# A change to a kernel

A Trainium2 kernel in raw Bass. Each change is traced through the code before it is run; then its result is given, and at the end why.

## The inputs

From the reference program:

~~~python
D_MODEL = 1024
BATCH = 1
SEQ = 512
DEPTH = 1
ATTN_HEADS = 8
ATTN_KV_HEADS = 2
ATTN_HEAD_DIM = 64
Q_PER_KV = ATTN_HEADS // ATTN_KV_HEADS
WINDOW = 128
ATTN_BLOCK = WINDOW
ATTN_WIDTH = ATTN_HEADS * ATTN_HEAD_DIM
KV_WIDTH = ATTN_KV_HEADS * ATTN_HEAD_DIM
HGRN_HEADS = 4
HGRN_KEY_DIM = 128
HGRN_VAL_DIM = 128
HGRN_WIDTH = HGRN_HEADS * HGRN_VAL_DIM
HGRN_KEY_WIDTH = HGRN_HEADS * HGRN_KEY_DIM
HGRN_CHUNK = 32
MIX_WIDTH = ATTN_WIDTH + HGRN_WIDTH
IN_SPLITS = [ATTN_WIDTH, KV_WIDTH, KV_WIDTH, HGRN_KEY_WIDTH, HGRN_KEY_WIDTH, HGRN_WIDTH, HGRN_WIDTH]
IN_WIDTH = sum(IN_SPLITS)
N_GROUPS = 4
EXPERTS_PER_GROUP = 8
N_EXPERTS = N_GROUPS * EXPERTS_PER_GROUP
TOP_K = 2
EXPERT_FF = D_MODEL // 4
NORM_EPS = 1e-6
NEG_INF = -1e30
CTX_LEN = 256
GRID_W = 64
SGU_WIDTH = 1024
SGU_GROUPS = 8
SGU_GROUP_DIM = SGU_WIDTH // SGU_GROUPS
CHUNK = 128
TINY_DIM = 64
ATTN_BLOCK_2 = 128
ROPE_BASE = 10000.0
NA_HEADS = 16
NA_HEAD_DIM = 32
NA_WIDTH = NA_HEADS * NA_HEAD_DIM
def setup_inputs(seed=0):
    out = dict(first_inputs(seed))
    for name, value in second_inputs(seed + 1).items():
        if name != "x":
            out[name + "_2"] = value
    return out
def setup_inputs(seed=0):
    import zlib
    import numpy as np
    out = dict(_drawn_inputs(seed))
    spreads = {}
    factors = {'ln1_pre': 2.955,
     'ln1_post': 3.207,
     'ln2_post': 13.303,
     'attn_out_norm': 3.31,
     'hgrn_lb': 8.0,
     'hgrn_out_norm': 3.701,
     'b_router_group': 8.0,
     'b_router_expert': 3.698,
     'b_in_2': 15.474,
     'sgu_ln_b_2': 82.647,
     'na_rpb_2': 29.793,
     'attn_sinks': 8.0,
     'ctx_2': 25.84,
     'b_ada_2': 3.023,
     'sgu_ln_g_2': 9.554,
     'sgu_b_s_2': 9.303,
     'c_ctx_2': 6.795,
     'tiny_w_o_2': 3.37,
     'b_router_2': 3.001}
    for name, (base, spread) in spreads.items():
        noise = np.random.default_rng([zlib.crc32(name.encode()), seed]).standard_normal(out[name].shape)
        drawn = base * np.exp(spread * noise) if base else spread * noise
        out[name] = __import__('jax').numpy.asarray(drawn.astype(out[name].dtype))
    for name, factor in factors.items():
        out[name] = (out[name] * factor).astype(out[name].dtype)
    return out
~~~

## The kernel

This version passes the check below. Parts that the changes do not touch are left out, as marked.

~~~python
import concourse.bass as bass
from concourse import mybir
from contextlib import ExitStack
F32 = mybir.dt.float32
F32R = mybir.dt.float32r
BF16 = mybir.dt.bfloat16
I32 = mybir.dt.int32
U32 = mybir.dt.uint32
ALU = mybir.AluOpType
ACT = mybir.ActivationFunctionType
AXX = mybir.AxisListType.X
EPS = 1e-6
# ... lines 13 to 37 left out
    def up(self, who, *key, by=1):
        self.count[who] = self.count.get(who, 0) + by
        if self.book.counting:
            assert key not in self.at, (self.name, key)
            self.at[key] = (who, self.count[who])
        assert self.at[key] == (who, self.count[who])
        return self.book.sem(f"{self.name}_{who}"), by
    def to(self, *key):
        if self.book.counting:
            return None, 0
        who, value = self.at[key]
        return self.book.sem(f"{self.name}_{who}"), value
# ... lines 50 to 52 left out
    def wait_ge(self, sem, value):
        if sem is not None and self.seen.get(id(sem), 0) < value:
            self.eng.wait_ge(sem, value)
            self.seen[id(sem)] = value
class Slot:
    def __init__(self, ring, at, ap, free, name):
        self.ring, self.at, self.ap, self.free, self.name = ring, at, ap, free, name
    def up(self):
        return self.ring.stage.up(f"slot{self.at}", *self.name, by=16)
# ... lines 62 to 71 left out
    def turn(self, stage, key, out, order=None):
        order = self.order if order is None else order
        at = order.pop(0)
        order.append(at)
        free = [st.to(*key) for st, key in self.until[at]]
        self.until[at] = [(stage, out)]
        self.table[(stage.name, key)] = at
        return Slot(self, at, self.bufs[at], free, (stage.name,) + key)
    def of(self, stage, *key):
        at = self.table.get((stage.name, key), 0) if self.book.counting else self.table[(stage.name, key)]
        return Slot(self, at, self.bufs[at], None, (stage.name,) + key)
def cut(ap, k):
    return ap.rearrange("p (a b) -> p a b", a=k)
def bc(ap, shape):
    return ap.broadcast_to(shape)
def build(nc, a, out):
    ctx = ExitStack()
    with ctx:
# ... lines 90 to 93 left out
        PS = ctx.enter_context(nc.psum_tensor("ps", [128, 4096], F32))[:, :]
        psum = [PS[:, 512 * i:512 * i + 512] for i in range(8)]
        banks = Ring(book, "bank", psum)
        top = [0]
        def mem(n, at=None):
            if at is None:
                at = top[0]
                top[0] += n
            assert at + n <= ARENA
            return A[:, at:at + n]
# ... lines 104 to 109 left out
        X = mem(4096)
# ... lines 111 to 113 left out
        ACC = mem(4096)
        SCR_AT = top[0]
        SCR = mem(4096)
# ... lines 117 to 121 left out
        ident = mem(128)
# ... lines 123 to 137 left out
        small = mem(256)
# ... lines 139 to 144 left out
        ones = mem(128)
# ... lines 146 to 208 left out
        def act_hi(act, w, st, i, q, W, n, need=()):
# ... lines 210 to 241 left out
        def pe_tokm(pe, w, st, i, q, c0, c1, W, H, bias=None, n=2048):
# ... lines 243 to 273 left out
        ADA = [(a["ada1"], MOD1, bada1, 1), (a["ada2"], MOD2, bada2, 2)]
# ... lines 275 to 294 left out
        def pe_ada(pe, w, n):
# ... lines 296 to 300 left out
            for i in range(2):
                s = ring.of(ada, "w", n, i)
                w.wait_ge(*s.landed)
                wv = cut(s.ap, 8)
# ... lines 305 to 328 left out
        def dve_ada(dve, w, n):
            layer, sec, half = PAIRS[n]
            _, MOD, bias, width = ADA[layer]
# ... lines 332 to 337 left out
        def dve_spread(dve, w, st, tag, layer, sec, G, need=()):
# ... lines 339 to 792 left out
        def pe_rows(pe, w, st, i, lhs, out):
            s = ring.of(st, "w", i)
            w.wait_ge(*s.landed)
            wv = cut(s.ap, 8)
# ... lines 797 to 992 left out
        def act_router1(act, w):
            w.wait_ge(*n2.to("g sub"))
            act.activation(g8[:, :, 0:4], g8[:, :, 0:4], ACT.Exp).then_inc(*n2.up("act", "g exp"))
            w.wait_ge(*n2.to("ez"))
            act.activation(ez, ez, ACT.Exp).then_inc(*n2.up("act", "e exp"))
# ... lines 998 to 1000 left out
        TB = [take(256) for _ in range(2)]
# ... lines 1002 to 1065 left out
        def pe_dispatch(pe, w, x, mask):
# ... lines 1067 to 1073 left out
            pe_mm(pe, [(ones, x.mask[:, t, :]) for t in range(4)], b.ap[:, 4 * E:5 * E]).then_inc(*x.st.up("pe", "counts"))
        def dve_ranks(dve, w, x, mask, weights):
            st = x.st
            w.wait_ge(*mask)
            for t in range(4):
                dve.tensor_tensor_scan(x.rank[:, t, :], ones[:, 0:x.E], x.mask[:, t, :], 0.0, ALU.mult, ALU.add).then_inc(
# ... lines 1080 to 1084 left out
            for i in range(3):
                src = x.weights if i == 0 else rest
                if i:
                    w.wait_ge(*st.to("rest", i - 1))
                dve.tensor_copy(x.field[:, :, :, 6 + i], src).then_inc(*st.up("dve", "part", i))
                w.wait_ge(*st.to("part", i))
                if i < 2:
                    dve.tensor_tensor(rest, src, x.field[:, :, :, 6 + i], ALU.subtract).then_inc(*st.up("dve", "rest", i))
# ... lines 1093 to 1104 left out
        def dve_dispatch_rest(dve, w, x):
# ... lines 1106 to 1112 left out
            dve.tensor_tensor_scan(x.ce, ones[:, 0:E], x.nb, 0.0, ALU.mult, ALU.add).then_inc(*st.up("dve", "ce"))
            w.wait_ge(*st.to("ce"))
            dve.tensor_scalar(x.pick, x.ce, eidx[:, 64:65], None, ALU.is_le, ALU.add, accum_out=x.oe).then_inc(*st.up("dve", "oe"))
# ... lines 1116 to 1133 left out
        def pe_whose(pe, w, x):
# ... lines 1135 to 1138 left out
            pe.matmul(b.ap[:, 0:128], bc(x.oe, [128, 128]), ident, start=True, stop=True).then_inc(*x.st.up("pe", "whose"))
# ... lines 1140 to 1164 left out
        def dve_number(dve, w, x, e):
            b, st, n = banks.of(x.st, "ni", e).ap, x.st, x.banks
            w.wait_ge(*st.to("ni", e))
            dve.tensor_reduce(x.got[:, e, :], b[:, 0:9 * n].rearrange("p (f s) -> p f s", s=3), AXX, ALU.add).then_inc(
# ... lines 1169 to 1176 left out
        def pool_gather(pool, w, x, e):
# ... lines 1178 to 1184 left out
            pool.indirect_dma_start(XG[u % NX][p:p + B, :], None, x.H,
                                    bass.IndirectOffsetOnAxis(ap=x.token[0:B, e:e + 1], axis=0),
                                    bounds_check=511, oob_is_err=False).then_inc(*x.st.up(f"xg{u % NX}", "xg", e, by=16))
# ... lines 1188 to 1197 left out
        def act_xrows(act, w, x, u):
# ... lines 1199 to 1201 left out
            act.activation(XB[u % 2][:, 0:512], banks.of(x.st, "xt", u, 0).ap, ACT.Copy).then_inc(*x.st.up("act", "xe", u, 0))
# ... lines 1203 to 1267 left out
        def pe_hidden(pe, w, x, e):
# ... lines 1269 to 1272 left out
            for j in range(x.B // 64):
                z = pe.transpose(b.ap[:, j * 128:(j + 1) * 128], HB[e % 2][:, j * 128:(j + 1) * 128], ident)
# ... lines 1275 to 1281 left out
        def pe_down_half(pe, bs, T, wv, s):
            for j in range(2):
                for h in range(2):
                    c = 64 * (s ^ h)
                    z = pe.matmul(bs[h][c:c + 64, :], T[:, s * 128 + 64 * j:s * 128 + 64 * j + 64],
                                  wv[:, j, h * 512:h * 512 + 512], start=j == 0, stop=j == 1, tile_position=(0, c))
            return z
        def pe_down(pe, w, x, e):
            st = x.st
            s = ring.of(st, "dn", e)
            wv, T = cut(s.ap, 2), TB[e % 2]
            bs = [banks.turn(st, ("d", e, i), ("y", e, i), BY) for i in range(x.banks)]
            for b in bs:
# ... lines 1295 to 1298 left out
            if x.B == 64:
                pe_down_half(pe, [bs[0].ap, bs[0].ap], T, wv, 0).then_inc(*st.up("pe", "d", e))
                return
            aps = [bs[0].ap, bs[1].ap]
            with pe.If(x.reg[e] > 0):
                pe_down_half(pe, aps, T, wv, 1)
            pe_down_half(pe, aps, T, wv, 0).then_inc(*st.up("pe", "d", e))
        def act_down(act, w, x, e):
            if x.B == 128:
# ... lines 1308 to 1311 left out
                act.activation(YB[e % 2][:, 0:512], banks.of(x.st, "d", e, 0).ap, ACT.Copy, scale=x.got[:, e, 2:3]).then_inc(
# ... lines 1313 to 1321 left out
        def pool_out(pool, w, x, e):
            for h in range(x.banks):
                w.wait_ge(*x.st.to("y", e, h))
                w.wait_ge(*x.st.to("row", e))
                pool.indirect_dma_start(x.rows_d, bass.IndirectOffsetOnAxis(ap=x.row[:, e, h:h + 1], axis=0),
                                        YB[e % 2][:, 512 * h:512 * h + 512], None, bounds_check=1024 * x.K - 1,
                                        oob_is_err=False).then_inc(*x.st.up(f"yo{e % 2}{h}", "yo", e, h, by=16))
        BX, BG, BY = [0, 1], [3, 4], [6, 7]
# ... lines 1330 to 1433 left out
        def dve_block(dve, x, up, done):
# ... lines 1435 to 1439 left out
            dve.tensor_reduce(x.seen, x.rank, AXX, ALU.add).then_inc(*up(3))
# ... lines 1441 to 1443 left out
            dve.tensor_reduce(x.one[:, :, 1], x.rank, AXX, ALU.add).then_inc(*up(5))
# ... lines 1445 to 1447 left out
            dve.tensor_reduce(x.one[:, :, 2], x.rank, AXX, ALU.add).then_inc(*up(7))
# ... lines 1449 to 1489 left out
        def pe_further(pe, w, x, L):
# ... lines 1491 to 1494 left out
            sp_, sa, sv = L.sem("pe"), L.sem("act"), L.sem("dve")
            XV = cut(XB[0], 8)[:, :, 0:x.B]
            c0, c1, c2 = cut(slots[0], 4), cut(slots[1], 4), cut(slots[2], 2)
            T = TB[0]
            with pe.If(n > 0):
                with pe.Fori(0, n) as i:
                    loop_turn(pe, L, i)
                    pe.wait_ge(L.sem("xg"), i * 16 + 16)
                    for q in range(2):
                        for c in range(4):
                            k = 4 * q + c
                            z = pe.transpose(psum[q][:, c * 128:(c + 1) * 128], XG[0][:, k * 128:(k + 1) * 128], ident)
                        z.then_inc(sp_, 1)
                    for q, c in ((0, c0), (1, c1)):
                        pe.wait_ge(L.sem(f"w{q}"), i * 16 + 17)
                        if q == 0:
                            pe.wait_ge(sa, i * L.KA + (LXE0 + 1))
                        else:
                            pe.wait_ge(sv, i * L.KV + (LXE1 + 1))
                        for k in range(4 * q, 4 * q + 4):
                            if x.B == 128:
                                z = pe.matmul(psum[3], XV[:, k, :], c[:, k % 4, :], start=k == 0, stop=k == 7)
                            else:
                                for j in range(2):
                                    z = pe.matmul(psum[3][64 * j:64 * j + 64, 0:256], XV[:, k, :],
                                                  c[:, k % 4, :][:, j * 256:j * 256 + 256], start=k == 0, stop=k == 7,
                                                  tile_position=(0, 64 * j))
# ... lines 1522 to 1525 left out
                    for j in range(x.B // 64):
                        z = pe.transpose(psum[5][:, j * 128:(j + 1) * 128], HB[0][:, j * 128:(j + 1) * 128], ident)
                    z.then_inc(sp_, 1)
                    pe.wait_ge(L.sem("w2"), i * 16 + 17)
                    pe.wait_ge(sv, i * L.KV + (LHTE + 1))
                    if x.B == 128:
                        for s in range(2):
                            for j in range(2):
                                for h in range(2):
                                    c = 64 * (s ^ h)
                                    z = pe.matmul(psum[6 + h][c:c + 64, :], T[:, j * 128 + 64 * s:j * 128 + 64 * s + 64],
                                                  c2[:, j, h * 512:h * 512 + 512], start=j == 0, stop=j == 1,
                                                  tile_position=(0, c))
                        z.then_inc(sp_, 1)
                    else:
                        for j in range(2):
                            for h in range(2):
                                z = pe.matmul(psum[6][64 * h:64 * h + 64, :], T[:, 64 * j:64 * j + 64],
                                              c2[:, j, h * 512:h * 512 + 512], start=j == 0, stop=j == 1,
                                              tile_position=(0, 64 * h))
# ... lines 1546 to 1553 left out
        def act_further(act, w, x, L):
# ... lines 1555 to 1557 left out
            sp_, sa, sv, so = L.sem("pe"), L.sem("act"), L.sem("dve"), L.sem("out")
            g, _, hv = loop_views(x)
            with act.If(n > 0):
                with act.Fori(0, n) as i:
                    loop_turn(act, L, i)
                    act.wait_ge(sp_, i * L.KP + (LXT[1] + 1))
                    act.activation(XB[0][:, 0:512], psum[0], ACT.Copy).then_inc(sa, 1)
                    act.wait_ge(sp_, i * L.KP + (LG1 + 1))
                    act.activation(hv, g, ACT.Silu).then_inc(sa, 1)
                    if x.B == 128:
# ... lines 1568 to 1570 left out
                        act.activation(YB[0][:, 0:512], psum[6], ACT.Copy, scale=x.now_s[:, 0:1]).then_inc(sa, 1)
            loop_over(act, L, n)
        def dve_further(dve, w, x, L):
# ... lines 1574 to 1577 left out
            sp_, sa, sv, so = L.sem("pe"), L.sem("act"), L.sem("dve"), L.sem("out")
            _, u, hv = loop_views(x)
            with dve.If(n > 0):
                with dve.Fori(0, n) as i:
# ... lines 1582 to 1588 left out
                    dve.wait_ge(sa, i * L.KA + (LSILU + 1))
# ... lines 1590 to 1659 left out
        def sp_combine(sp, w, x, st, bufs):
            n, parts = min(x.K, 4) * 1024, max(1, x.K // 4)
            rows = x.rows_d.rearrange("(t p q) d -> t p (q d)", t=4, p=128)
            for i in range(4 * parts):
# ... lines 1664 to 1666 left out
                sp.dma_start(bufs[i % len(bufs)], rows[t, :, q * n:(q + 1) * n]).then_inc(
                    *st.up(f"rows{i % len(bufs)}", "rows", i, by=16))
# ... lines 1669 to 1722 left out
        UT = cut(take(4096), 8)
# ... lines 1724 to 1731 left out
        BIN_AT = at
# ... lines 1733 to 1737 left out
        free_at = at
# ... lines 1739 to 1742 left out
        TO = take(256)
        NQ = cut(ACC[:, 0:2048], 4)
        NK = cut(ACC[:, 2048:4096], 4)
        NV_AT = BIN_AT + 512
        NV = [SCR[:, 512 * i:512 * i + 512] for i in range(4)] + [mem(512, NV_AT + 512 * i) for i in range(4)]
        VTT = [mem(1024, free_at + 1024 * i) for i in range(2)]
        BV = small[:, 56:60]
        NKC = cut(SCR[:, 2048:3072], 4)
        NVC = cut(SCR[:, 3072:4096], 2)
        L2 = ("late", 6)
        RS = 32 ** -0.5
        BQ, BK = small[:, 48:52], small[:, 52:56]
        def act_l2(act, w):
            w.wait_ge(*ca.to("x", 3))
            act.dma_start(CXT, a["ctx"].rearrange("(t p) d -> p t d", p=128)).then_inc(*l2.up("ctx", "ctx", by=16))
# ... lines 1758 to 1767 left out
            for i, (dst, src) in enumerate(late):
                act.dma_start(dst, src).then_inc(*l2.up("late", "late", i, by=16))
# ... lines 1770 to 1772 left out
        def dve_l2(dve, w):
            dve_scale_cols(dve, w, nx, "G", 1, 1, 0, nmix, G2)
            dve_scale_cols(dve, w, nx, "Gc", 1, 1, 1, nmix, G2c)
            dve.tensor_scalar(BQ, binc[:, 8:12], RS, None, ALU.mult).then_inc(*l2.up("dve", "bq"))
# ... lines 1777 to 1784 left out
        w2 = stage("w2")
        win2 = a["win2"]
        SRC2 = [win2[4 + i] for i in range(4)] + [win2[8][:, 0:1536]] + [win2[i] for i in range(4)]
        SRC2 += [win2[9 + i] for i in range(6)] + [win2[15 + i // 2 + 4 * (i % 2)] for i in range(8)]
        CTX2 = (4, 11, 12, 13, 14)
        NBIAS = [BIN[0:1, 1216 + i * 256:1216 + (i + 1) * 256] for i in range(2)]
        def width2(i):
            return 1536 if i == 4 else 2048
        def sp_w2(sp, w):
# ... lines 1794 to 1803 stand in the diff
                s = ring.turn(w2, ("up", name, i), ("up", name, i, 1))
                for f in s.free:
                    w.wait_ge(*f)
                sp.dma_start(s.ap[:, 0:n], src[i]).then_inc(*s.up())
        def act_hi2(act, w, i):
            for q in range(2):
                act_hi(act, w, w2, i, q, W2S, width2(i))
        def dve_lo2(dve, w, i):
            for q in range(2):
# ... lines 1813 to 1816 left out
        def pe_w2_tokm(pe, w, i, m, bias):
            for q in range(2):
                pe_tokm(pe, w, w2, i, q, 0, m, W2S, HP2, bias, width2(i)).then_inc(*w2.up("pe", "mm", i, q))
        def pe_ctx_tokm(pe, w, i, c0, c1, bias):
            s = ring.of(w2, "w", i)
            w.wait_ge(*s.landed)
            wv = cut(s.ap[:, 0:width2(i)], 8)
# ... lines 1824 to 1827 left out
            for tt in range(2):
                z = pe_mm(pe, [(HC[:, k, tt * 128:(tt + 1) * 128], wv[:, k, c0:c1]) for k in range(8)] + [(ones[0:1, :], bias)],
                          b.ap[:, tt * m:(tt + 1) * m])
            z.then_inc(*w2.up("pe", "ctx", i))
        def pe_ctx_feat(pe, w, i):
            s = ring.of(w2, "w", i)
            w.wait_ge(*s.landed)
            wv = cut(s.ap, 8)
            for j in range(2):
# ... lines 1837 to 1839 left out
                pe_mm(pe, [(wv[:, k, j * 128:(j + 1) * 128], HC[:, k, :]) for k in range(8)], b.ap[:, 0:256]).then_inc(
                    *w2.up("pe", *(("ctx", i) if j else ("ctx0", i))))
        def pe_v(pe, w):
# ... lines 1843 to 1850 left out
            wv = cut(s.ap[:, 0:1536], 8)
# ... lines 1852 to 1854 left out
            pe_mm(pe, [(wv[:, k, 64:128], HC[:, k, :]) for k in range(8)], b.ap[0:64, 0:256]).then_inc(*w2.up("pe", "ctx0", 4))
            pe_ctx_tokm(pe, w, 4, 128, 192, BIN[0:1, 1152:1216])
        def act_v(act, w):
# ... lines 1858 to 1868 left out
            act.activation(TKC[0:64, :], banks.of(w2, "ck", 4).ap[0:64, 0:256], ACT.Identity, bias=binc[0:64, 45:46]).then_inc(
# ... lines 1870 to 1906 left out
        s1, mu, s2, r2 = (small[:, 4 * i:4 * i + 4] for i in range(4))
# ... lines 1908 to 1910 left out
        def act_u(act, w):
            for i in range(5, 9):
                act_hi2(act, w, i + 1)
                w.wait_ge(*w2.to("mm", i, 1))
                for j in range(2):
                    c = 2 * (i - 5) + j
                    act.activation(UT[:, c, :], banks.of(w2, "f", i, j).ap, ACT.Gelu, bias=binc[:, c:c + 1]).then_inc(
# ... lines 1918 to 1922 left out
        def dve_u(dve, w):
            for i in range(5, 9):
                dve_lo2(dve, w, i + 1)
                if i == 5:
                    w.wait_ge(*w2.to("tout", 3, 1))
                    for t in range(4):
                        dve.tensor_reduce(s1[:, t:t + 1], VN[:, t, :], AXX, ALU.add).then_inc(*lnst.up("dve", "sum", t))
# ... lines 1930 to 1948 left out
        stat = [small[:, 64 + 4 * i:68 + 4 * i] for i in range(3)]
        WST = JUNK
        TS, TT_, TO_ = [0, 1, 2, 3], [4, 5, 6], [7]
        def pe_ta_ready(pe, w):
            for q in range(2):
# ... lines 1954 to 1957 left out
                for t in range(4):
                    z = pe.transpose(b.ap[0:64, t * 128:(t + 1) * 128], RO[q][:, t * 64:(t + 1) * 64], ident)
                z.then_inc(*ta.up("pe", "q", q))
            for half in range(2):
# ... lines 1962 to 1965 left out
                for g in range(4):
                    z = pe.transpose(b.ap[:, g * 128:(g + 1) * 128], WSQ[:, 4 * half + g, :], ident)
                z.then_inc(*ta.up("pe", "ws", half))
        def pe_ta(pe, w):
# ... lines 1970 to 1974 left out
            for i in range(6):
# ... lines 1976 to 1982 left out
                if 1 <= i <= 4:
# ... lines 1984 to 1987 left out
                    w.wait_ge(*ta.to("exp", k))
                    for c in range(6):
                        bb = b1 if c < 4 else b2
                        z = pe.transpose(bb.ap[:, c % 4 * 128:(c % 4 + 1) * 128], PBUF[k % 3][:, c * 128:(c + 1) * 128], ident)
# ... lines 1992 to 2005 left out
            for t in range(4):
                z = pe.transpose(b.ap[0:64, t * 128:(t + 1) * 128], TO[:, t * 64:(t + 1) * 64], ident)
            z.then_inc(*ta.up("pe", "tot"))
        def act_ta(act, w):
            w.wait_ge(*lnst.to("vn", 3))
            for half in range(2):
                w.wait_ge(*ta.to("ws", half))
                act.activation(WST[:, half * 512:(half + 1) * 512], banks.of(ta, "ws", half).ap, ACT.Copy).then_inc(
                    *ta.up("act", "wst", half))
            for i in range(5):
                if i < 4:
# ... lines 2017 to 2022 left out
                    act.activation(P[:, 512:768], banks.of(ta, "s2", i).ap[:, 0:256], ACT.Copy, scale=0.125).then_inc(
                        *ta.up("act", "e2", i))
                    w.wait_ge(*ta.to("neg", i))
                    act.activation(P, P, ACT.Exp, bias=st[:, 1:2], accum_out=st[:, 2:3]).then_inc(*ta.up("act", "exp", i))
                if i >= 1:
# ... lines 2028 to 2031 left out
                    act.activation(PTB[k % 2][:, 0:4, :], cut(banks.of(ta, "t1", k).ap, 4), ACT.Copy).then_inc(*ta.up("act", "pt1", k))
        def dve_ta(dve, w):
# ... lines 2034 to 2036 left out
            for i in range(6):
                if i < 4:
                    P, st = PBUF[i % 3], stat[i % 3]
                    if i >= 3:
                        w.wait_ge(*ta.to("t", i - 3))
                        w.wait_ge(*ta.to("exp", i - 3))
# ... lines 2043 to 2046 left out
                    dve.tensor_reduce(st[:, 0:1], P, AXX, ALU.max).then_inc(*ta.up("dve", "max", i))
# ... lines 2048 to 2055 left out
                if i >= 2:
                    k = i - 2
                    st = stat[k % 3]
                    w.wait_ge(*ta.to("exp", k))
                    dve.reciprocal(st[:, 3:4], st[:, 2:3]).then_inc(*ta.up("dve", "inv", k))
                    w.wait_ge(*ta.to("inv", k))
                    w.wait_ge(*ta.to("o", k))
                    dve.tensor_scalar(TO[:, k * 64:(k + 1) * 64], banks.of(ta, "o", k).ap[:, 0:64], st[:, 3:4], None,
# ... lines 2064 to 2066 left out
        sg = stage("sg")
        def pe_sg(pe, w):
            for g in range(8):
                b = banks.turn(sg, ("mm", g), ("oa", g))
# ... lines 2071 to 2074 left out
                cols = slice(g * 128, (g + 1) * 128)
                pe.matmul(cut(b.ap, 4), ones[0:1, :], bc(BSR[0:1, cols].unsqueeze(1), [1, 4, 128]), start=True, stop=False,
                          skip_group_check=True)
                for n in range(4):
                    pe.matmul(b.ap[:, n * 128:(n + 1) * 128], VN[:, n, cols], WST[:, cols], start=False, stop=False,
                              skip_group_check=True)
                w.wait_ge(*ta.to("totT"))
                pe.matmul(b.ap, TWO[0:64, cols], TQ[0:64, :], start=False, stop=True, skip_group_check=True).then_inc(
                    *sg.up("pe", "mm", g))
        def dve_sg(dve, w):
            w.wait_ge(*w2.to("out", 8, 1))
            for g in range(8):
                w.wait_ge(*sg.to("mm", g))
                dve.tensor_tensor(UT[:, g, :], UT[:, g, :], banks.of(sg, "mm", g).ap, ALU.mult).then_inc(*sg.up("dve", "oa", g))
# ... lines 2089 to 2100 left out
        def pe_v_bias(pe, w):
# ... lines 2102 to 2105 left out
            for c in range(4):
                z = pe.matmul(b.ap[:, c:c + 1], BIN[0:1, 1216 + 128 * c:1344 + 128 * c], ones[0:1, 0:1], start=True, stop=True)
            z.then_inc(*w2.up("pe", "bv"))
        def pe_v_turn(pe, w, c):
# ... lines 2110 to 2114 left out
            for n in range(8):
                o = (b0, b1)[n // 4].ap[:, 128 * (n % 4):128 * (n % 4) + 128]
                z = pe.transpose(o, VTT[c % 2][:, 128 * n:128 * n + 128], ident)
            z.then_inc(*w2.up("pe", "vt", c))
        def act_v_tiles(act, w, c):
            i, j = 13 + c // 2, c % 2
            src = rows_of(banks.of(w2, "f", i, j).ap)
            if c == 0:
                w.wait_ge(*sg.to("oa", 7))
# ... lines 2124 to 2127 left out
            act.activation(out[:, 0:4:3], src.rearrange("p k (n m) -> p n k m", n=2), ACT.Identity, bias=BV[:, c:c + 1]).then_inc(
                *w2.up("act", "vtile", c))
            for n in (1, 2):
                act.activation(out[:, n], window(banks.of(w2, "f", i, j).ap, n), ACT.Identity, bias=BV[:, c:c + 1]).then_inc(
                    *w2.up("act", *(("vtile1", c) if n == 1 else ("out", i, j))))
        def act_v_turned(act, w, c):
            w.wait_ge(*w2.to("vt", c))
            act.activation(cut(SCR[:, 0:2048], 4)[:, :, 128 * c:128 * c + 128], cut(banks.of(w2, "va", c).ap, 4),
                           ACT.Copy).then_inc(*w2.up("act", "nva", c))
        def act_qkv(act, w):
            w.wait_ge(*sg.to("mm", 7))
            w.wait_ge(*l2.to("bk"))
            for i in range(9, 15):
                act_hi2(act, w, i + 1)
                w.wait_ge(*w2.to("mm", i, 1))
                if i >= 13:
                    for j in range(2):
                        act_v_tiles(act, w, 2 * (i - 13) + j)
                    continue
# ... lines 2147 to 2154 stand in the diff
                                       bias=binc[:, 12 + c:13 + c]).then_inc(*w2.up("act", "out", i, j))
                if i >= 11:
                    for j in range(2):
                        c = (2 * (i - 9) + j) % 4
                        w.wait_ge(*w2.to(*(("ctx", i) if j else ("ctx0", i))))
                        act.activation(NKC[:, c, :], banks.of(w2, "ck", i, j).ap[:, 0:256], ACT.Identity, scale=-1.0,
                                       bias=BK[:, c:c + 1]).then_inc(
                            *w2.up("act", "ckout", i, j))
        def dve_qkv(dve, w):
            w.wait_ge(*sg.to("mm", 7))
            for i in range(9, 15):
# ... lines 2166 to 2169 left out
                if i < 13:
                    continue
                c = slice((i - 13) * 256, (i - 12) * 256)
                w.wait_ge(*w2.to("ctx", i))
                dve.tensor_copy(NVC[:, :, c], cut(banks.of(w2, "cv", i).ap, 2)).then_inc(*w2.up("dve", "cvout", i))
            for c in range(4):
                w.wait_ge(*w2.to("vt", c))
                dve.tensor_copy(cut(mem(2048, NV_AT), 4)[:, :, 128 * c:128 * c + 128],
                                cut(banks.of(w2, "vb", c).ap, 4)).then_inc(*w2.up("dve", "nvb", c))
        na = stage("na")
# ... lines 2180 to 2327 stand in the diff
                pe_w2_feat(pe, w, 16 + 2 * i)
                sa, sb = ring.of(w2, "up", "a", i), ring.of(w2, "up", "b", i)
# ... lines 2330 to 2336 stand in the diff
                        w.wait_ge(*s.landed)
                        w.wait_ge(*need)
                        pe_mm(pe, [(wv[:, k, js], R(k)) for k in range(n)], b.ap).then_inc(*w2.up("pe", "up", name, i, j))
        def act_gates(act, w):
            w.wait_ge(*na.to("least", 4 * NU - 1))
            for i in range(4):
                act_hi2(act, w, 16 + 2 * i)
                if i < 3:
                    act_hi2(act, w, 17 + 2 * i)
                for j in range(2):
                    c = 2 * i + j
                    for q in range(2):
# ... lines 2349 to 2351 left out
                        act.activation(SG[q], banks.of(w2, "f", 15 + 2 * i + q, j).ap, ACT.Sigmoid,
                                       bias=binc[:, 16 + 8 * q + c:17 + 8 * q + c]).then_inc(
                            *w2.up("act", "out", 15 + 2 * i + q, j))
        def dve_gates(dve, w):
            for i in range(4):
# ... lines 2357 to 2359 left out
                for j in range(2):
# ... lines 2361 to 2367 left out
                    w.wait_ge(*na.to("o", NU - 1))
                    dve.tensor_tensor(MT[:, c, :], SG[0], SG[1], ALU.add).then_inc(*w2.up("dve", "mt", c))
        v2, n3 = stage("v2"), stage("n3")
        GMX, GFF = (mem(1024, free_at + 1024 * n) for n in range(2))
# ... lines 2372 to 2397 left out
        def dve_v2(dve, w):
            w.wait_ge(*na.to("o", NU - 1))
# ... lines 2400 to 2431 left out
            dve.tensor_tensor(mk, mk, sc, ALU.mult).then_inc(*n3.up("dve", "scores"))
            w.wait_ge(*n3.to("scores"))
            dve.tensor_reduce(ws, mk, AXX, ALU.add).then_inc(*n3.up("dve", "total"))
            w.wait_ge(*n3.to("total"))
            dve.reciprocal(ws, ws).then_inc(*n3.up("dve", "inv"))
            w.wait_ge(*n3.to("inv"))
# ... lines 2438 to 2447 left out
        def sp_sh(sp, w):
            for q, (src, out_) in enumerate(zip(SH, (("gu", 1, 0), ("gu", 1, 1), ("d", 3, 1)))):
# ... lines 2450 to 2452 left out
                sp.dma_start(s.ap, src).then_inc(*s.up())
            ring.order.remove(s.at)
        def pe_sh_gate(pe, w, j, q):
# ... lines 2456 to 2461 left out
            wv = cut(s.ap, 8)
            pe_mm(pe, [(wv[:, k, j * 128:(j + 1) * 128], ht3[:, k, :]) for k in range(8)], b.ap).then_inc(
# ... lines 2464 to 2516 left out
        ssx, rx = small[:, 0:4], small[:, 4:8]
        def sp_xb(sp, w):
            def more(e):
                if e == 1:
                    for i, at_ in enumerate((8, 6, 7)):
# ... lines 2522 to 2527 left out
            for t in range(4):
                w.wait_ge(*cb.to("out", t))
                sp.dma_start(ov[:, t, :], x3[:, t, :]).then_inc(*cb.up("stored", "stored", t, by=16))
# ... lines 2531 to 2535 left out
        def act_xb(act, w):
            act_experts(act, w, xb)
            act_further(act, w, xb, fb)
            act.dma_start(FN, row("final_g")).then_inc(*cb.up("fn", "fn", by=16))
            for t in range(4):
# ... lines 2541 to 2543 left out
                act.activation(YB[0], x3[:, t, :], ACT.Square, accum_out=ssx[:, t:t + 1]).then_inc(*cb.up("act", "sq", t))
# ... lines 2545 to 2649 left out
            dve_u(dve, w)
            dve_ta(dve, w)
            dve_sg(dve, w)
            dve_qkv(dve, w)
            dve_na(dve, w)
            dve_gates(dve, w)
            dve_v2(dve, w)
            dve_sh(dve, w)
            dve_xb(dve, w)
# ... lines 2659 to 2664 stand in the diff
            ring.order[:] = range(NS)
            sp_first(sp, w)
            for n in range(4):
                sp_ada(sp, w, n)
            sp_win1(sp, w)
            sp_at1(sp, w)
            sp_wo(sp, w)
            sp_xa(sp, w)
            sp_w2(sp, w)
# ... lines 2674 to 2700 left out
def _lay(i):
# ... lines 2702 to 2724 left out
    o["ident"] = np.eye(128, dtype=f)
    o["ones"] = np.ones((128, 128), f)
# ... lines 2727 to 2738 left out
    inv = (f(10000.0) ** (-np.arange(16, dtype=f) / f(16))).astype(f)
    ang = (pos[:, :, None] * inv).astype(f)
# ... lines 2741 to 2773 left out
    o["ltri"] = np.triu(np.ones((128, 128), f), 1)
# ... lines 2775 to 2795 left out
    o["nabias"] = nb.reshape(16, 128, 1024)
# ... lines 2797 to 2811 left out
~~~

## The check

Each version is built for the chip and then run in the instruction-level simulator with its race detector on. The run must end, and the outputs must be finite and agree with the reference within bounds. A version can fail by a data race, a semaphore race, a deadlock, NaN or inf, wrong values, a read of memory that it has not written, or a refusal by the build. The simulator fills memory that was never written with NaN and refuses most reads of bytes that still belong to an earlier tile.

## Change 1, to the kernel above

~~~diff
--- before.py
+++ after.py
@@ -1794,10 +1794,13 @@
             ring.order[:] = [0, 1]
             for i in range(23):
                 if i == 18:
-                    sp_na(sp, w)
+                    for u in range(3, NU):
+                        sp_na(sp, w, u)
                 if i >= 18 and i % 2 == 0:
                     sp_up(sp, w, (i - 18) // 2)
                 sp_weight(sp, w, w2, i, SRC2[i], width2(i), ("ctx", i) if i in CTX2 else ("lo", i, 1))
+                if 13 <= i <= 15:
+                    sp_na(sp, w, i - 13)
             sp_up(sp, w, 3)
         def sp_up(sp, w, i):
             for name, src, n in (("a", a["wupa"], 2048), ("b", a["wupb"], 1024)):
@@ -2147,8 +2150,8 @@
                 for j in range(2):
                     c = (2 * (i - 9) + j) % 4
                     if i < 11:
-                        act.activation(NQ[:, c, :].rearrange("p (j k m) -> p j k m", j=4, k=8),
-                                       rows_of(banks.of(w2, "f", i, j).ap).rearrange("p k (j m) -> p j k m", j=4), ACT.Identity, scale=RS,
+                        act.activation(NQ[:, c, :].rearrange("p (j m k) -> p j m k", j=4, k=8),
+                                       banks.of(w2, "f", i, j).ap.rearrange("p (k j m) -> p j m k", k=8, j=4), ACT.Identity, scale=RS,
                                        bias=BQ[:, c:c + 1]).then_inc(*w2.up("act", "out", i, j))
                     else:
                         act.activation(NK[:, c, :], banks.of(w2, "f", i, j).ap, ACT.Identity,
@@ -2180,148 +2183,157 @@
         NOFF = (0, 8, 24, 32)
         NU = 16
         NBB = [mem(2048, o) for o in (GA_AT, free_at + 2048, free_at + 4096)]
-        NPN = [mem(512, (free_at if i < 4 else BIN_AT - 2048) + 512 * i) for i in range(5)]
+        NPN = [mem(512, o) for o in (free_at, free_at + 512, free_at + 1024, free_at + 1536, BIN_AT, free_at + 6144)]
         NPT = [mem(512, HC_AT + 512 * i) for i in range(8)]
-        NRD = [TO[:, 128 * i:128 * i + 128] for i in range(2)]
-        CMIN = [small[:, 32 + 4 * i:36 + 4 * i] for i in range(2)]
+        CMIN = [small[:, 32 + 2 * i:34 + 2 * i] for i in range(4)]
         LEAST = [small[:, 40 + i:41 + i] for i in range(8)]
+        SUMS = [small[:, 64 + i:65 + i] for i in range(8)]
+        SHARE = [small[:, 72 + 2 * i:74 + 2 * i] for i in range(4)]
         OBT = NQ
-        NS_, NT_, NO_ = [0, 1, 2, 3], [4, 5], [6, 7]
+        NS_, NT_, NO_ = [0, 1, 2, 3], [4, 5, 6], [7]
         def rows_of(v):
             return v.rearrange("p (k m) -> p k m", k=8)
         def window(v, j):
             return rows_of(v)[:, :, NOFF[j]:NOFF[j] + 32]
-        def sp_na(sp, w):
+        def sp_na(sp, w, u):
+            c, j = u // 4, u % 4
             w.wait_ge(*sg.to("oa", 7))
             w.wait_ge(*ca.to("x", 3))
-            for u in range(NU):
-                c, j = u // 4, u % 4
-                if u >= 3:
-                    w.wait_ge(*na.to("least", 4 * (u - 3) + 3))
-                for r in range(8):
-                    src = a["nabias"][4 * c:4 * c + 4, 16 * j:16 * j + 16, (7 - r) * 64:(7 - r) * 64 + 512]
-                    sp.dma_start(cut(NBB[u % 3][16 * r:16 * r + 16, :], 4), src.rearrange("h q m -> q h m")).then_inc(
-                        *na.up(f"bias{u % 3}", "bias", u, r, by=16))
-        def pe_na_scores(pe, w, u):
+            if u >= 3:
+                w.wait_ge(*na.to("least", 4 * (u - 3) + 3))
+            for r in range(8):
+                src = a["nabias"][4 * c:4 * c + 4, 16 * j:16 * j + 16, (7 - r) * 64:(7 - r) * 64 + 512]
+                sp.dma_start(cut(NBB[u % 3][r:128:8, :], 4), src.rearrange("h q m -> q h m")).then_inc(
+                    *na.up(f"bias{u % 3}", "bias", u, r, by=16))
+        def pe_na_scores(pe, w, p):
+            u = p // 2
             c, j = u // 4, u % 4
             q = NQ[:, c, 128 * j:128 * j + 128]
             k = window(NK[:, c, :], j)
-            bs = [banks.turn(na, ("s", u, r), ("exp", 4 * u + r), NS_) for r in range(4)]
+            bs = [banks.turn(na, ("s", i), ("exp", i), NS_) for i in (2 * p, 2 * p + 1)]
             for b in bs:
                 for f in b.free:
                     w.wait_ge(*f)
-            for r in range(4):
+            for n, r in enumerate((2 * (p % 2), 2 * (p % 2) + 1)):
                 h = slice(32 * r, 32 * r + 32)
-                pe.matmul(bs[r].ap[:, 256:512], q[h], NKC[h, c, :], start=True, stop=True, tile_position=(32 * r, 0),
+                pe.matmul(bs[n].ap[:, 256:512], q[h], NKC[h, c, :], start=True, stop=True, tile_position=(32 * r, 0),
                           skip_group_check=True)
-            for r in range(4):
+            for n, r in enumerate((2 * (p % 2), 2 * (p % 2) + 1)):
                 h = slice(32 * r, 32 * r + 32)
-                pe.matmul(cut(bs[r].ap[:, 0:256], 8), q[h], k[h], start=True, stop=True, tile_position=(32 * r, 0),
-                          skip_group_check=True).then_inc(*na.up("pe", "scores", u, r))
-        def pe_na_turn(pe, w, u, r):
-            i = 4 * u + r
+                pe.matmul(cut(bs[n].ap[:, 0:256], 8), q[h], k[h], start=True, stop=True, tile_position=(32 * r, 0),
+                          skip_group_check=True).then_inc(*na.up("pe", "scores", 2 * p + n))
+        def pe_na_turn(pe, w, i):
             b = banks.turn(na, ("t", i), ("pt", i), NT_)
             for f in b.free:
                 w.wait_ge(*f)
-            w.wait_ge(*na.to("exp", i))
+            w.wait_ge(*na.to("shares", i))
             for t in range(4):
-                z = pe.transpose(b.ap[:, t * 128:(t + 1) * 128], NPN[i % 5][:, t * 128:(t + 1) * 128], ident)
+                z = pe.transpose(b.ap[:, t * 128:(t + 1) * 128], NPN[i % 6][:, t * 128:(t + 1) * 128], ident)
             z.then_inc(*na.up("pe", "t", i))
         def pe_na_out(pe, w, u):
             c, j = u // 4, u % 4
-            b = banks.turn(na, ("o", u), ("out", u), NO_)
-            for f in b.free:
-                w.wait_ge(*f)
+            if j == 0:
+                for f in banks.turn(na, ("o", c), ("out", c), NO_).free:
+                    w.wait_ge(*f)
+            o = banks.of(na, "o", c).ap[:, 128 * j:128 * j + 128]
             for r in range(4):
                 w.wait_ge(*na.to("pt", 4 * u + r))
-            for half in range(2):
-                for t in range(4):
-                    for r in range(4):
-                        h = slice(128 * c + 32 * r, 128 * c + 32 * r + 32)
-                        v = ones[:, 0:32] if half else (NV[2 * j + t][:, h] if t < 2 else NVC[:, t - 2, h])
-                        z = pe.matmul(b.ap[32 * r:32 * r + 32, 128 * half:128 * half + 128], v,
-                                      NPT[(4 * u + r) % 8][:, 128 * t:128 * t + 128], start=t == 0, stop=t == 3,
-                                      skip_group_check=True, tile_position=(0, 32 * r))
+            for t in range(4):
+                for r in range(4):
+                    h = slice(128 * c + 32 * r, 128 * c + 32 * r + 32)
+                    v = NV[2 * j + t][:, h] if t < 2 else NVC[:, t - 2, h]
+                    z = pe.matmul(o[32 * r:32 * r + 32, :], v, NPT[(4 * u + r) % 8][:, 128 * t:128 * t + 128], start=t == 0,
+                                  stop=t == 3, skip_group_check=True, tile_position=(0, 32 * r))
             z.then_inc(*na.up("pe", "o", u))
         def pe_na(pe, w):
-            NS_[:], NT_[:], NO_[:] = [0, 1, 2, 3], [4, 5], [6, 7]
+            NS_[:], NT_[:], NO_[:] = [0, 1, 2, 3], [4, 5, 6], [7]
             w.wait_ge(*w2.to("ckout", 12, 1))
             w.wait_ge(*w2.to("cvout", 14))
             w.wait_ge(*w2.to("nvb", 3))
             w.wait_ge(*w2.to("nva", 3))
-            for u in range(NU + 2):
-                if 1 <= u <= NU:
-                    for r in range(3):
-                        pe_na_turn(pe, w, u - 1, r)
-                if u >= 2:
-                    pe_na_out(pe, w, u - 2)
-                if u < NU:
-                    pe_na_scores(pe, w, u)
-                if 1 <= u <= NU:
-                    pe_na_turn(pe, w, u - 1, 3)
+            for p in range(2 * NU + 3):
+                if p < 2 * NU:
+                    pe_na_scores(pe, w, p)
+                if p >= 4 and p % 2 == 0:
+                    pe_na_out(pe, w, p // 2 - 2)
+                if 2 <= p < 2 * NU + 2:
+                    pe_na_turn(pe, w, 2 * p - 4)
+                    pe_na_turn(pe, w, 2 * p - 3)
         def act_na(act, w):
             w.wait_ge(*w2.to("vt", 3))
             for c in range(4):
                 act_v_turned(act, w, c)
-            for u in range(NU + 1):
-                if u:
-                    for r in range(3):
-                        act_na_turned(act, w, 4 * (u - 1) + r)
-                if u < NU:
-                    for r in range(4):
-                        i = 4 * u + r
-                        w.wait_ge(*na.to("least", i))
-                        if i >= 5:
-                            w.wait_ge(*na.to("t", i - 5))
-                        act.activation(NPN[i % 5], banks.of(na, "s", u, r).ap, ACT.Exp, scale=-1.0, bias=LEAST[i % 8]).then_inc(
-                            *na.up("act", "exp", i))
+            for p in range(2 * NU + 4):
+                if p >= 11 and p % 8 == 3:
+                    act_na_out(act, w, (p - 11) // 8)
+                if 2 <= p < 2 * NU + 2:
+                    act_na_turned(act, w, 2 * p - 4)
+                if p < 2 * NU:
+                    act_na_exp(act, w, 2 * p)
+                if 2 <= p < 2 * NU + 2 and p % 2 == 0:
+                    act_na_turned(act, w, 2 * p - 3)
+                if p < 2 * NU:
+                    act_na_exp(act, w, 2 * p + 1)
+        def act_na_exp(act, w, i):
+            w.wait_ge(*na.to("least", i))
+            if i >= 6:
+                w.wait_ge(*na.to("t", i - 6))
+            if i >= 8:
+                w.wait_ge(*na.to("inv", i // 2 - 4))
+            act.activation(NPN[i % 6], banks.of(na, "s", i).ap, ACT.Exp, scale=-1.0, bias=LEAST[i % 8],
+                           accum_out=SUMS[i % 8]).then_inc(*na.up("act", "exp", i))
         def act_na_turned(act, w, i):
             w.wait_ge(*na.to("t", i))
             if i >= 8:
                 w.wait_ge(*na.to("o", i // 4 - 2))
             act.activation(NPT[i % 8], banks.of(na, "t", i).ap, ACT.Copy).then_inc(*na.up("act", "pt", i))
+        def act_na_out(act, w, c):
+            w.wait_ge(*na.to("o", 4 * c + 3))
+            act.activation(OBT[:, c, :].rearrange("p (k j m) -> p j m k", k=8, j=4),
+                           banks.of(na, "o", c).ap.rearrange("p (j m k) -> p j m k", j=4, k=8), ACT.Copy).then_inc(
+                *na.up("act", "out", c))
         def dve_na(dve, w):
             w.wait_ge(*w2.to("ctx", 14))
-            for u in range(NU + 2):
-                if u < NU:
-                    j = u % 4
-                    w.wait_ge(*na.to("scores", u, 3))
-                    if u >= 2:
-                        w.wait_ge(*na.to("least", 4 * (u - 2) + 3))
-                    dve.tensor_reduce(CMIN[u % 2], cut(PS[:, 0:2048], 4)[:, :, 256:512], AXX, ALU.min).then_inc(
-                        *na.up("dve", "cmin", u))
-                    w.wait_ge(*na.to("cmin", u))
-                    for r in range(4):
-                        i = 4 * u + r
-                        w.wait_ge(*na.to("bias", u, 7))
+            for p in range(2 * NU + 2):
+                if p < 2 * NU:
+                    u = p // 2
+                    w.wait_ge(*na.to("scores", 2 * p + 1))
+                    if p >= 4:
+                        w.wait_ge(*na.to("least", 2 * p - 7))
+                    dve.tensor_reduce(CMIN[p % 4], cut(PS[:, 1024 * (p % 2):1024 * (p % 2) + 1024], 2)[:, :, 256:512], AXX,
+                                      ALU.min).then_inc(*na.up("dve", "cmin", p))
+                    w.wait_ge(*na.to("cmin", p))
+                    w.wait_ge(*na.to("bias", u, 7))
+                    for n in range(2):
+                        i = 2 * p + n
                         if i >= 8:
                             w.wait_ge(*na.to("exp", i - 8))
-                        s = cut(banks.of(na, "s", u, r).ap[:, 0:256], 8)
-                        bias = window(NBB[u % 3][:, 512 * r:512 * r + 512], j)
-                        dve.tensor_tensor_reduce(s, s, bias, -1.0, CMIN[u % 2][:, r:r + 1], ALU.add, ALU.min,
+                        s = cut(banks.of(na, "s", i).ap[:, 0:256], 8)
+                        bias = window(NBB[u % 3][:, 512 * (i % 4):512 * (i % 4) + 512], u % 4)
+                        dve.tensor_tensor_reduce(s, s, bias, -1.0, CMIN[p % 4][:, n:n + 1], ALU.add, ALU.min,
                                                  LEAST[i % 8]).then_inc(*na.up("dve", "least", i))
-                if 1 <= u <= NU:
-                    i = 4 * (u - 1) + 3
+                        if n == 0 and p:
+                            dve_na_share(dve, w, p - 1)
+                if p == 2 * NU:
+                    dve_na_share(dve, w, p - 1)
+                if p >= 2 and p % 2:
+                    i = 2 * p - 3
                     w.wait_ge(*na.to("t", i))
                     if i >= 8:
                         w.wait_ge(*na.to("o", i // 4 - 2))
                     dve.tensor_copy(NPT[i % 8], banks.of(na, "t", i).ap).then_inc(*na.up("dve", "pt", i))
-                if u >= 2:
-                    dve_na_out(dve, w, u - 2)
-        def dve_na_out(dve, w, u):
-            c, j = u // 4, u % 4
-            w.wait_ge(*na.to("o", u))
-            o = banks.of(na, "o", u).ap
-            if u >= 2:
-                w.wait_ge(*na.to("out", u - 2))
-            dve.reciprocal(NRD[u % 2], o[:, 128:256]).then_inc(*na.up("dve", "inv", u))
-            w.wait_ge(*na.to("inv", u))
-            dve.tensor_tensor(OBT[:, c, 128 * j:128 * j + 128], o[:, 0:128], NRD[u % 2], ALU.mult).then_inc(
-                *na.up("dve", "out", u))
+        def dve_na_share(dve, w, p):
+            w.wait_ge(*na.to("exp", 2 * p + 1))
+            if p >= 4:
+                w.wait_ge(*na.to("shares", 2 * p - 7))
+            dve.reciprocal(SHARE[p % 4], small[:, 64 + 2 * p % 8:66 + 2 * p % 8]).then_inc(*na.up("dve", "inv", p))
+        def pool_na(pool, w):
+            for i in range(4 * NU):
+                w.wait_ge(*na.to("inv", i // 2))
+                pool.tensor_scalar(NPN[i % 6], NPN[i % 6], SHARE[i // 2 % 4][:, i % 2:i % 2 + 1], None, ALU.mult).then_inc(
+                    *na.up("pool", "shares", i))
         MT = cut(SCR, 8)
         SG = [JUNK[:, 0:512], JUNK[:, 512:1024]]
-        def natural(k):
-            return OBT[:, k, :].rearrange("p (j k m) -> p k j m", j=4, k=8)
         def pe_gates(pe, w):
             for i in range(4):
                 pe_w2_feat(pe, w, 15 + 2 * i)
@@ -2330,7 +2342,7 @@
                 wa, wb = cut(sa.ap, 8), cut(sb.ap[:, 0:1024], 4)
                 for j in range(2):
                     js = slice(j * 128, (j + 1) * 128)
-                    for name, s, wv, R, n, need in (("a", sa, wa, lambda k: UT[:, k, :], 8, sg.to("oa", 7)), ("b", sb, wb, natural, 4, na.to("out", NU - 1))):
+                    for name, s, wv, R, n, need in (("a", sa, wa, lambda k: UT[:, k, :], 8, sg.to("oa", 7)), ("b", sb, wb, lambda k: OBT[:, k, :], 4, na.to("out", 3))):
                         b = banks.turn(w2, ("u" + name, i, j), ("m" + name, i, j))
                         for f in b.free:
                             w.wait_ge(*f)
@@ -2659,6 +2671,7 @@
         def pool_program(pool):
             w = Waits(pool)
             pool_xa(pool, w)
+            pool_na(pool, w)
             pool_xb(pool, w)
         def sp_program(sp):
             w = Waits(sp)
~~~

### Trace

1. The hunks in order.
 - `sp_w2`: units 0 to 2 of the bias load follow weights 13, 14 and 15; units 3 to 15 stay before weight 18.
 - `act_qkv`: `NQ` is stored in (j m k) order instead of (j k m).
 - Buffers: `NPN` has six slots, the sixth at `free_at + 6144`. `NRD` goes; `CMIN` becomes four pairs; `SUMS` takes small[64:72] and `SHARE` small[72:80]. Transposes use banks 4, 5, 6 and outputs use bank 7.
 - `sp_na`: destination partitions are `r:128:8`.
 - PE, ACT and DVE run on pairs p of heads, not units. Pool multiplies the probabilities by the reciprocal sum before the transposes.
 - `act_na_out` writes `OBT` once per c; `pe_gates` reads `OBT` directly and waits `na.to("out", 3)`; `pool_program` gains `pool_na`.

2. Early bias loads. Can SP block on `sg.to("oa", 7)` while holding a weight that sg needs? The ring has two slots, so weight 13 takes the slot of weight 11, freed by `("ctx", 11)`. `pe_sg` needs no weight beyond weight 9, which `act_u` and `dve_u` split in their last trip, and ACT and DVE start qkv only after `sg.to("mm", 7)`. Weights 16 and 17 still go out before the first `least` wait, at u=3, so SP does not block there either.
 Are the NBB bytes free then? `VTT` covers free_at..free_at+2048, while NBB[1] and NBB[2] start at free_at+2048 and free_at+4096. The two waits stayed inside `sp_na`. The former owners of `GA_AT` and the upper free area stand in omitted lines, so this closes only as far as the printed names: nothing printed in qkv uses those bytes.

3. Query order. Does the permutation agree everywhere? The source bank is token order (k j m), and the destination position is 128j + 8m + k. Scores take columns 128j..128j+127, so score partition = 8m + k. `NBB[u % 3][r:128:8, :]` selects r, r+8, ..., r+120, which is 16 partitions (r=7 ends at 127), filled in the order q=m with row shift 7-r. That is partition 8m + r with r=k, as required. The partition step is in dim 0 of a DMA; the Trainium skill's DMA page objects to partition steps in later dims. Keys keep (k, m) order, so `NV` and `NVC` need no change.
 On the way out, bank 7 holds (j m k) and `act_na_out` writes `(k j m)` viewed as j m k. This is the inverse, so `lambda k: OBT[:, k, :]` replaces `natural` correctly. Each pattern has partitions and three free dims.

4. Score banks. p=0 gets banks 0 and 1, p=1 gets 2 and 3, p=2 gets 0 and 1 again after exp 0 and exp 1. `PS[:, 1024 * (p % 2):...]` names the same banks, and `NS_` is reset at the start of `pe_na`. `cmin` waits `scores 2p+1`, so both banks are complete. `exp` waits `least i`, itself behind cmin, so no bank is shared at that moment by ACT and DVE. The two row tiles of a pair write different banks; matmuls in one bank belong to one row tile.

5. Coverage of transposed tiles. ACT copies i=2p-4 for p=2..33, that is 0,2,...,62. For even p, ACT also takes 2p-3: 1,5,...,61. DVE takes odd p from 3 to 33: 3,7,...,63. All 64 tiles appear once. PE turns 0..63 and its outputs run at p=4..34 for u=0..15. ACT outputs occur at p=11, 19, 27 and 35, inside `range(2 * NU + 4)`. Shares 0..30 are issued inside the DVE loop and 31 at p=32.

6. Is there a wait cycle? Take p=10.
 - PE scores need exp 17 from ACT p=8. PE output u=3 needs pt 15, which DVE copies at p=9. PE turn 16 needs share 8, issued at DVE p=9 after exp 17. Turn 17 needs pt 14 from ACT p=9.
 - ACT copy 16 needs that turn; exp 20 needs t 14 from PE p=9 and inv 6; copy 17 and exp 21 follow. Least 21 sits behind share 9, which needs exp 19 from ACT p=9.
 - DVE waits shares 11 for share 9, long before.
 - At ACT p=11, `act_na_out` 0 waits o 3 from PE p=10; PE p=12 waits out 0 before u=4.
 Every dependence reaches an earlier instruction. First trip: p=0 has no share. Last: DVE p=33 copies 63 after PE p=33, PE p=34 forms o 15, ACT p=35 writes out 3. No cycle.

7. Reuse of small buffers. SUMS[i%8]: exp i waits inv i//2-4; for i=8 that is inv 0, which read entries 0 and 1. SHARE[p%4]: inv p waits shares 2p-7, the second reader of pair p-4. `64 + 2 * p % 8` groups as 64+((2p)%8): p=5 gives 66:68, the slots of i=10 and 11. CMIN[p%4] waits least 2p-7, also the second reader of p-4. LEAST waits exp i-8. `stat` at 64:76 was last read in ta, which precedes sg; CMIN and LEAST fill 32:48 and BQ starts at 48.

8. NPN and Pool. Exp i fills all 512 columns and accumulates the matching sum, so the sum covers window and context as the removed ones matmul did. DVE waits exp 2p+1, Pool waits inv, PE waits shares, and exp i+6 waits t i. The in-place Pool multiply touches SBUF only, each core within its own partitions. This chain orders every writer and reader. Slots 0 to 3 overwrite `VTT`, whose PE reads precede the scores on the same engine; slot 4 was already BIN_AT in the old formula (BIN_AT-2048+2048).
 Could slot 5 collide? NBB[2] ends exactly at free_at+6144. The arena size and the owner of the following 512 columns are in omitted lines; `mem` asserts only the arena end. This remains open.

9. Bank 7. Each u starts four groups with `start=t == 0`, one per column tile. The PSUM page says start clears bits over the bank in the written quadrant and not data. Earlier j columns are already finished, and no earlier group accumulates again, so the cleared bits do no harm. Quadrants r are separate, so interleaving t and r is safe. ACT reads after o 4c+3; PE rewrites only after out c.

10. OBT aliases NQ. Writing OBT[:, c] waits o 4c+3, and the scores that read NQ[:, c] end at p=8c+7, before that output at p=8c+10; TensorE matmuls complete in order. `pe_gates` waits out 3, and ACT's queue is strict FIFO, so all four c are written. `dve_gates` still waits o 15 before MT overwrites SCR, where NV lives.

11. Weighing. The riskiest new access is the Pool rewrite of NPN, closed by `w.wait_ge(*na.to("shares", i))` before the transposes and the `t` wait of i-6 before reuse. Layout, banks and ordering all agree. The residue is placement: free_at+6144 and the earlier writes at GA_AT depend on omitted lines. The forecast is a pass.

Verdict before the run: it passes the check (chance of passing: 82 in 100).

### Result

The version passed the check. It also gave the right result on a Trainium2 chip.

## Why change 1 passed

A near version was refused by the build:

~~~text
AssertionError: tensor_scalar on nc.gpsimd: op0=divide and op1=bypass must each be one of bypass, add, subtract, mult, max, min, is_equal, is_gt, is_ge, is_le, is_lt, the Pool engine's TENSOR_SCALAR op set (neuron-cc: NCC_IXCG966 "Instruction engine check failed (Pool)"; a bit-vector op pair is a Vector-engine-only form there, NCC_IBIR766). not_equal and the bit-vector ops run on nc.vector.tensor_scalar; divide, pow, mod and abs_max on neither engine's tensor_scalar
  line 2695, in build: @block.gpsimd
  line 2697, in _: pool_program(eng)
  line 2661, in pool_program: pool_na(pool, w)
[cut]
~~~

From that version to this one:

~~~diff
--- before.py
+++ after.py
@@ -2189,4 +2189,5 @@
         LEAST = [small[:, 40 + i:41 + i] for i in range(8)]
         SUMS = [small[:, 64 + i:65 + i] for i in range(8)]
+        SHARE = [small[:, 72 + 2 * i:74 + 2 * i] for i in range(4)]
         OBT = NQ
         NS_, NT_, NO_ = [0, 1, 2, 3], [4, 5, 6], [7]
@@ -2278,4 +2279,6 @@
             if i >= 6:
                 w.wait_ge(*na.to("t", i - 6))
+            if i >= 8:
+                w.wait_ge(*na.to("inv", i // 2 - 4))
             act.activation(NPN[i % 6], banks.of(na, "s", i).ap, ACT.Exp, scale=-1.0, bias=LEAST[i % 8],
                            accum_out=SUMS[i % 8]).then_inc(*na.up("act", "exp", i))
@@ -2310,4 +2313,8 @@
                         dve.tensor_tensor_reduce(s, s, bias, -1.0, CMIN[p % 4][:, n:n + 1], ALU.add, ALU.min,
                                                  LEAST[i % 8]).then_inc(*na.up("dve", "least", i))
+                        if n == 0 and p:
+                            dve_na_share(dve, w, p - 1)
+                if p == 2 * NU:
+                    dve_na_share(dve, w, p - 1)
                 if p >= 2 and p % 2:
                     i = 2 * p - 3
@@ -2316,8 +2323,14 @@
                         w.wait_ge(*na.to("o", i // 4 - 2))
                     dve.tensor_copy(NPT[i % 8], banks.of(na, "t", i).ap).then_inc(*na.up("dve", "pt", i))
+        def dve_na_share(dve, w, p):
+            w.wait_ge(*na.to("exp", 2 * p + 1))
+            if p >= 4:
+                w.wait_ge(*na.to("shares", 2 * p - 7))
+            dve.reciprocal(SHARE[p % 4], small[:, 64 + 2 * p % 8:66 + 2 * p % 8]).then_inc(*na.up("dve", "inv", p))
         def pool_na(pool, w):
             for i in range(4 * NU):
-                w.wait_ge(*na.to("exp", i))
-                pool.tensor_scalar(NPN[i % 6], NPN[i % 6], SUMS[i % 8], None, ALU.divide).then_inc(*na.up("pool", "shares", i))
+                w.wait_ge(*na.to("inv", i // 2))
+                pool.tensor_scalar(NPN[i % 6], NPN[i % 6], SHARE[i // 2 % 4][:, i % 2:i % 2 + 1], None, ALU.mult).then_inc(
+                    *na.up("pool", "shares", i))
         MT = cut(SCR, 8)
         SG = [JUNK[:, 0:512], JUNK[:, 512:1024]]
~~~

The change normalises the probabilities on Pool, in place, before the transposes. The likeliest place to break is that new instruction: its operation must be one Pool accepts, and its scalar must exist before it reads it.

The near version used `pool.tensor_scalar(NPN[i % 6], NPN[i % 6], SUMS[i % 8], None, ALU.divide)`. The message refuses `op0=divide`: Pool's set has `mult` but no `divide`, and neither engine's `tensor_scalar` takes it. That rule comes from the message. The build stopped there, so the near version's waits were not run.

The passing version moves the division to the Vector engine, `dve.reciprocal(SHARE[p % 4], ...)`, and leaves Pool with `ALU.mult`. That adds a hop, and the code orders it:
- `dve_na_share` waits `exp 2p+1`, so both sums of the pair are written.
- Pool waits `na.to("inv", i // 2)`.
- `SHARE` reuse waits `shares 2p-7`, the second reader of pair p-4.
- `SUMS` reuse waits `inv i // 2 - 4`, since the reader of the sums is now the reciprocal.

PE waits `shares i` before transposing, and the exponential waits `t i-6` before overwriting the slot. Pool touches SBUF only.

The trace in hindsight. The forecast was right. Steps 7 and 8 decided it, by following `SUMS`, `SHARE` and `NPN` through `inv`, `shares` and `t`. Step 8 checked Pool's memory but never asked whether `ALU.mult` is in its operation set, the point on which the near version failed.

In step 6, share 9 follows n=0 in the loop of p=10, so it stands between least 20 and least 21, and exp 20 waits inv 6 (20//2-4), as the trace says.

Steps 2 and 8 rested on left-out lines for the owners at `GA_AT` and `free_at + 6144`; the passing run found no conflict there in the simulator, and the chip run gave the right result.

To carry over. When elementwise work moves to Pool, check the operation against the set Pool's instruction accepts, and when a division is split into reciprocal and multiply, move the buffer-reuse waits to the new reader of each buffer.
